# A change to a kernel

A Trainium2 kernel in Tile. Each change is traced through the code before it is run; then its result is given, and at the end why.

## The inputs

From the reference program:

~~~python
D_MODEL = 1024
BATCH = 1
SEQ = 512
DEPTH = 2
RW_HEADS = 8
RW_HEAD_DIM = 64
RW_WIDTH = RW_HEADS * RW_HEAD_DIM
RW_DECAY_RANK = 64
RW_ICLR_RANK = 64
RW_GATE_RANK = 128
RW_COLS = 3 * RW_WIDTH + RW_DECAY_RANK + RW_ICLR_RANK + RW_GATE_RANK
RW_GN_EPS = 64e-5
RET_HEADS = 4
RET_QK_DIM = 64
RET_V_DIM = 128
RET_QK_WIDTH = RET_HEADS * RET_QK_DIM
RET_V_WIDTH = RET_HEADS * RET_V_DIM
RET_COLS = 2 * RET_QK_WIDTH + 2 * RET_V_WIDTH
RET_CHUNK = 128
ROPE_BASE = 10000.0
SG_GROUPS = 4
SG_CHUNK = 128
SG_WIDTH = 512
SG_GROUP_DIM = SG_WIDTH // SG_GROUPS
SG_COLS = 2 * SG_WIDTH
N_BRANCH = 3
BRANCH_WIDTH = 512
GATE_COLS = N_BRANCH * D_MODEL
IN_COLS = RW_COLS + RET_COLS + SG_COLS + GATE_COLS
D_FF = 2816
CONV_WIDTH = 3
EPS = 1e-6
kernel_name = "hybrid_rwkv7_retention_sgu_gated_merge"
~~~

The reference program's inputs, by name, type and shape:

~~~text
x: float32 [1, 512, 1024]
norm1_g: float32 [2, 1024]
w_in: float32 [2, 1024, 7424]
rw_mu: float32 [2, 1792]
rw_w0: float32 [2, 512]
rw_w_up: float32 [2, 64, 512]
rw_a0: float32 [2, 512]
rw_a_up: float32 [2, 64, 512]
rw_g_up: float32 [2, 128, 512]
rw_k_k: float32 [2, 512]
rw_k_a: float32 [2, 512]
rw_r_k: float32 [2, 8, 64]
rw_lnx_g: float32 [2, 8, 64]
rw_lnx_b: float32 [2, 8, 64]
sg_ln_g: float32 [2, 512]
sg_ln_b: float32 [2, 512]
sg_w_s: float32 [2, 4, 128, 128]
sg_b: float32 [2, 4, 128]
w_branch: float32 [2, 3, 512, 1024]
w_out: float32 [2, 1024, 1024]
norm2_g: float32 [2, 1024]
ffn_w_up: float32 [2, 1024, 5632]
ffn_conv_w: float32 [2, 3, 5632]
ffn_conv_b: float32 [2, 5632]
ffn_w_down: float32 [2, 2816, 1024]
final_g: float32 [1024]
~~~

## The kernel

This version passes the check below. Parts that the changes do not touch are left out, as marked.

~~~python
import math
from contextlib import ExitStack
import numpy as np
import concourse.bass as bass
from concourse import mybir
F32 = mybir.dt.float32
F32R = mybir.dt.float32r
AF = mybir.ActivationFunctionType
ALU = mybir.AluOpType
AX = mybir.AxisListType
ADD, SUB, MUL, POW, MAX = ALU.add, ALU.subtract, ALU.mult, ALU.pow, ALU.max
L = 2
D = 1024
S = 512
NC = 4
# ... lines 16 to 21 stand in the diff
for _n, _w in (("n1", 8), ("mu", 14), ("kk", 4), ("ka", 4), ("a0", 4), ("rk", 4), ("lg", 4), ("lb", 4),
               ("n2", 8), ("cw0", 44), ("cw1", 44), ("cw2", 44), ("cb", 44), ("fg", 8)):
    PC[_n] = _o
    _o += _w
NPC = _o
CC = {}
_o = 0
for _n, _w in (("ident", 128), ("mstr", 128), ("mmix", 384), ("tri", 128), ("trx", 128), ("bones", 128),
               ("ones", 128), ("bones2", 2), ("rmask", 512), ("kdec", 4), ("rdec", 2), ("mhalf", 32)):
    CC[_n] = _o
    _o += _w
NCC = _o
class Emit:
    def __init__(self, ctx, tc, a):
# ... lines 36 to 46 stand in the diff
    def nm(self, s):
        self.cnt += 1
        return f"{s}_{self.cnt}"
    def u(self, shape=(128, 512), dt=F32, n="u"):
        return self.up.tile(list(shape), dt, name=self.nm(n), tag="u")
    def acc(self, shape=(128, 512)):
# ... lines 53 to 73 stand in the diff
    def mm3(self, ps, w, x, start, stop):
        (wh, wl), (xh, xl) = w, x
        mm = self.nc.tensor.matmul
# ... lines 77 to 101 stand in the diff
                    o = pss[c // 2][:, c % 2, :]
                    ts = slice(c * 128, c * 128 + 128)
                    first = k == 0 and c % 2 == 0
                    nc.tensor.matmul(o, xl[:, ts], wh[:, ws], start=first, stop=False, skip_group_check=True)
# ... lines 106 to 126 stand in the diff
        nc.gpsimd.tensor_tensor(rs, ms, self.c("mhalf")[:, 0:4], op=POW)
        dg = self.u((128, 4, 128), n="dg")
        for c in range(NC):
# ... lines 130 to 144 stand in the diff
        return self.con[:, CC[n]:end]
    def p(self, n, j):
        return self.pc[:, PC[n] + j:PC[n] + j + 1]
# ... lines 148 to 188 stand in the diff
        cols = {}
        omu = self.small((128, 14), "omu")
        V.tensor_scalar(omu, self.pc[:, PC["mu"]:PC["mu"] + 14], -1.0, 1.0, op0=MUL, op1=ADD)
        ha0 = self.small((128, 4), "ha0")
        V.tensor_scalar(ha0, self.pc[:, PC["a0"]:PC["a0"] + 4], 0.5, None, op0=MUL)
        hka = self.small((128, 4), "hka")
# ... lines 195 to 238 stand in the diff
            f = self.small((128, 4), "f", bufs=10)
            V.reciprocal(f[:, 0:3], Eex[:, 128:512:128])
            V.tensor_tensor(f[:, 0:3], f[:, 0:3], Ein[:, 127:511:128], op=MUL)
# ... lines 242 to 283 stand in the diff
                for hh in range(2):
                    ks = slice(64 * hh, 64 * hh + 64)
                    T.matmul(pms[hh][:, c, :], bt[ks, cs], at[ks, cs], start=True, stop=True)
# ... lines 287 to 293 stand in the diff
        St = [None] * 4
        yT = []
        for c in range(NC):
# ... lines 297 to 306 stand in the diff
                    ks = slice(64 * hh, 64 * hh + 64)
                    pm = self.sm((128, 3, 128))
# ... lines 309 to 330 stand in the diff
                    T.matmul(py[:, ms], Rt[m][:, cs], St[m], start=True, stop=False, skip_group_check=True)
                for hh in range(2):
                    vs = slice(64 * hh, 64 * hh + 64)
                    o = py[:, m * 128 + 64 * hh:m * 128 + 64 * hh + 64]
# ... lines 335 to 357 stand in the diff
            V.tensor_scalar(s2, s2, 1.0 / 64, 64e-5, op0=MUL, op1=ADD)
            rs = self.small((128, 8), "rs8")
# ... lines 360 to 383 stand in the diff
        for b in range(4):
            P = slice(32 * b, 32 * b + 32)
            V.transpose(NS[P, :, :], MT[P, :, 32 * b:32 * b + 32].rearrange("p u t -> p t u"))
        for k in range(31):
            r, c = 31 - k, k + 1
            tmp = TMP[:, :r * c].rearrange("p (r c) -> p r c", c=c)
            V.tensor_tensor(tmp, NS[:, k + 1:, k:k + 1].to_broadcast([128, r, c]),
                            TS[:, k:k + 1, :c].to_broadcast([128, r, c]), op=MUL)
            V.tensor_tensor(TS[:, k + 1:, :c], TS[:, k + 1:, :c], tmp, op=ADD)
# ... lines 393 to 399 stand in the diff
            gs = slice(8 * g, 8 * g + 8)
            z = self.sm((128, 8, 32))
# ... lines 402 to 408 stand in the diff
            for i, u in enumerate(us):
                for q in (0, 64):
                    T.matmul(pt[q:q + 32, i, :], zs[q + 32:q + 64, i, :], MT[q + 32:q + 64, u, q + 32:q + 64], start=True, stop=True)
            for q in (0, 64):
                A.copy(MT[q:q + 32, gs, q + 32:q + 64], pt[q:q + 32])
# ... lines 414 to 425 stand in the diff
                T.matmul(pt[:, i, :], Z[64:128, i, :], MT[64:128, u, 64:128], start=True, stop=True)
# ... lines 427 to 443 stand in the diff
                ov = o.rearrange("p c (h e d) -> p (c h) e d", e=2, d=32)
                b = self.u((128, 8, 2, 32), n="rb_")
                V.tensor_tensor(ov, src, Cc.unsqueeze(2).to_broadcast([128, 8, 2, 32]), op=MUL)
                V.tensor_tensor(b[:, :, 0, :], src[:, :, 1, :], Ss, op=MUL)
                V.tensor_tensor(b[:, :, 1, :], src[:, :, 0, :], Ss, op=MUL)
                V.tensor_tensor(ov[:, :, 0, :], ov[:, :, 0, :], b[:, :, 0, :], op=SUB)
                V.tensor_tensor(ov[:, :, 1, :], ov[:, :, 1, :], b[:, :, 1, :], op=ADD)
                ro.append(o)
                if blk == 1:
                    kk = self.u((128, 2, 256), n="kd")
                    V.tensor_tensor(kk.rearrange("p c (h d) -> p c h d", d=64), o.rearrange("p c (h d) -> p c h d", d=64),
                                    self.c("kdec").unsqueeze(1).unsqueeze(3).to_broadcast([128, 2, 4, 64]), op=MUL)
# ... lines 456 to 468 stand in the diff
            pss = self.blkT(l, 18 + 2 * b)
# ... lines 470 to 500 stand in the diff
                Rn = self.small((128, 2, 128), "R")
                if c == 0:
                    V.tensor_copy(Rn, pk)
                else:
# ... lines 505 to 549 stand in the diff
            mv = self.small((128, 2), "bmv")
            V.bn_aggr(mv, st)
            ve = self.small((128, 1), "bve")
            V.tensor_scalar(ve, mv[:, 1:2], 1e-6, None, op0=ADD)
            rs = self.small((128, 1), "brs")
            nc.gpsimd.tensor_tensor(rs, ve, self.c("mhalf")[:, 0:1], op=POW)
# ... lines 556 to 637 stand in the diff
            A.activation(th, g, AF.Tanh, scale=0.5)
            V.scalar_tensor_tensor(th, th, 1.0, g, op0=ADD, op1=MUL)
            V.tensor_tensor(th, th, v, op=MUL)
            hi, lo = at(), at()
            A.copy(hi, th)
# ... lines 643 to 660 stand in the diff
                xd.append(d)
        return out, xd
_INV_FREQ = [float.fromhex(s) for s in (
    "0x1.0000000000000p+0 0x1.7c65c60000000p-1 0x1.1a9f260000000p-1 0x1.a3f4960000000p-2 "
    "0x1.3803020000000p-2 0x1.cfa0800000000p-3 0x1.5875480000000p-3 0x1.ffd7080000000p-4 "
    "0x1.7c47540000000p-4 0x1.1a88860000000p-4 0x1.a3d2fc0000000p-5 0x1.37ea0a0000000p-5 "
# ... lines 667 to 670 left out
    "0x1.ff5c2c0000000p-13 0x1.7bec160000000p-13 0x1.1a44b60000000p-13 0x1.a36e2e0000000p-14").split()]
def _constants():
    i = np.arange(128)
    con = {}
    con["ident"] = np.eye(128)
# ... lines 676 to 678 left out
    con["mmix"] = np.concatenate([lt, le, le], 1)
    mid = (i[:, None] <= 63) * np.ones((128, 128))
    con["tri"] = le - mid
    con["trx"] = lt - mid
    con["bones"] = ((i[:, None] // 64) == (i[None, :] // 64)).astype(np.float64)
    con["ones"] = np.ones((128, 128))
    con["bones2"] = ((i[:, None] // 64) == np.arange(2)[None]).astype(np.float64)
    lg = np.log(1.0 - 2.0 ** (-5.0 - np.arange(4))).astype(np.float32).astype(np.float64)
    rm = le[:, None, :] * np.exp(-(i[:, None, None] + 1.0) * lg[None, :, None]) * 0.125
    con["rmask"] = rm[:, [0, 2, 1, 3]].reshape(128, 512)
    con["kdec"] = np.exp((127.0 - i[:, None]) * lg[None]) * 0.125
    con["rdec"] = np.exp(128.0 * lg)[2 * np.arange(2)[None] + i[:, None] // 64]
    con["mhalf"] = np.full((128, 32), -0.5)
    c = np.concatenate([con[n] for n in CC], 1).astype(np.float32)
    ang = np.arange(S, dtype=np.float32)[:, None] * np.asarray(_INV_FREQ, np.float32)[None]
    cs = np.stack([np.cos(ang.astype(np.float64)), np.sin(ang.astype(np.float64))], 0)
    qd = np.exp((np.arange(S) % 128 + 1.0)[:, None] * lg[None])
    q = cs[:, :, None, :] * qd[None, :, :, None]
    k = np.repeat(cs[:, :, None, :], 4, 2)
    rot = np.concatenate([q, k], 0).reshape(4, 4, 128, 128).transpose(2, 0, 1, 3)
    return c, np.ascontiguousarray(rot).astype(np.float32)
def _chunks(w):
    K, N = w.shape
    return w.reshape(K // 128, 128, N // 128, 128).transpose(2, 1, 0, 3).reshape(N // 128, 128, K)
# ... lines 703 to 706 left out
def _layout(i):
    wall, wdn, pcols = [], [], []
    for l in range(L):
# ... lines 710 to 713 left out
        for j in range(2):
            parts.append(_tblock(w[:, RWC + 256 * j:RWC + 256 * j + 256]))
        for j in range(2):
            wv = w[:, RWC + 512 + 512 * j:RWC + 1024 + 512 * j].reshape(D, 4, 128)
            for e in range(2):
                parts.append(_tblock(wv[:, [e, e + 2]].reshape(D, 256)))
# ... lines 720 to 733 left out
        pcols.append(np.concatenate([_cols(c[n]) for n in PC], 1))
# ... lines 735 to 758 left out
~~~

## The check

Each version is built for the chip and then run in the instruction-level simulator with its race detector on. The run must end, and the outputs must be finite and agree with the reference within bounds. A version can fail by a data race, a semaphore race, a deadlock, NaN or inf, wrong values, a read of memory that it has not written, or a refusal by the build. The simulator fills memory that was never written with NaN and refuses most reads of bytes that still belong to an earlier tile. Tile gives a tile its slot at its first write; tiles of one tag take their slots in the order in which the code first writes them, while other ready work may be reordered; a deadlock over slots is found when the kernel is built.

## Change 1, to the kernel above

~~~diff
--- before.py
+++ after.py
@@ -16,6 +16,7 @@
 NFF = 22
 DFF = 2816
 RWC, RETC, SGC = 1792, 1536, 1024
+NU, NR, NFP = 36, 29, 18
 EXP_HALF = math.exp(-0.5)
 PC = {}
 _o = 0
@@ -36,11 +37,13 @@
         self.tc, self.nc, self.a = tc, tc.nc, a
         tp = lambda n, b, **k: ctx.enter_context(tc.tile_pool(name=n, bufs=b, **k))
         self.cp = tp("cp", 1)
-        self.wp = tp("wp", 3)
-        self.up = tp("up", 61)
+        self.wp = tp("wp", 4)
+        self.up = tp("up", NU)
+        self.rg = tp("rg", NR)
         self.sp = tp("sp", 2)
         self.pa = tp("pa", 3, space=bass.MemoryType.PSUM)
-        self.ps = tp("ps", 4, space=bass.MemoryType.PSUM)
+        self.ps = tp("ps", 3, space=bass.MemoryType.PSUM)
+        self.pf = tp("pf", 1, space=bass.MemoryType.PSUM)
         self.py = tp("py", 1, space=bass.MemoryType.PSUM)
         self.dp = tp("dp", 1, space=bass.MemoryType.DRAM)
         self.cnt = 0
@@ -53,21 +56,28 @@
         return self.pa.tile(list(shape), F32, name=self.nm("acc"), tag="acc")
     def sm(self, shape=(128, 512)):
         return self.ps.tile(list(shape), F32, name=self.nm("sm"), tag="sm")
+    def fs(self, shape=(128, 512)):
+        return self.pf.tile(list(shape), F32, name=self.nm("fs"), tag="fs")
     def small(self, shape, n="s", bufs=None):
         kw = {} if bufs is None else {"bufs": bufs}
         return self.sp.tile(list(shape), F32, name=self.nm(n), tag=n, **kw)
-    def wunit(self, src, n=1024):
+    def rw(self, shape, n, bufs):
+        return self.rwp.tile(list(shape), F32, name=self.nm(n), tag=n, bufs=bufs)
+    def r(self, shape=(128, 512), dt=F32, n="r"):
+        return self.rg.tile(list(shape), dt, name=self.nm(n), tag="r")
+    def wunit(self, src, n=512):
         nc = self.nc
-        raw = self.wp.tile([128, 1024], F32, name=self.nm("wr"), tag="wr")
-        hi = self.wp.tile([128, 1024], F32R, name=self.nm("wh"), tag="wh")
-        lo = self.wp.tile([128, 1024], F32R, name=self.nm("wl"), tag="wl")
+        raw = self.wp.tile([128, 512], F32, name=self.nm("wr"), tag="wr")
+        hi = self.wp.tile([128, 512], F32R, name=self.nm("wh"), tag="wh")
+        lo = self.wp.tile([128, 512], F32R, name=self.nm("wl"), tag="wl")
         with self.tc.high_priority():
             nc.sync.dma_start(raw[:, :n], src)
             nc.scalar.copy(hi[:, :n], raw[:, :n])
             nc.vector.tensor_tensor(lo[:, :n], raw[:, :n], hi[:, :n], op=SUB)
         return hi, lo
-    def split(self, src):
-        hi, lo = self.u(dt=F32R, n="hi"), self.u(dt=F32R, n="lo")
+    def split(self, src, al=None):
+        al = al or self.u
+        hi, lo = al(dt=F32R, n="hi"), al(dt=F32R, n="lo")
         self.nc.scalar.copy(hi, src)
         self.nc.vector.tensor_tensor(lo, src, hi, op=SUB)
         return hi, lo
@@ -77,25 +87,26 @@
         mm(ps, wh, xl, start=start, stop=False)
         mm(ps, wh, xh, start=False, stop=False)
         mm(ps, wl, xh, start=False, stop=stop)
-    def matF(self, ps, units, xs):
-        k = 0
-        for hi, lo, off, nk in units:
+    def matF(self, ps, src, xs):
+        K = len(xs)
+        for k0 in range(0, K, 4):
+            nk = min(4, K - k0)
+            hi, lo = self.wunit(src[:, k0 * 128:(k0 + nk) * 128], nk * 128)
             for j in range(nk):
-                sl = slice(off + j * 128, off + j * 128 + 128)
-                self.mm3(ps, (hi[:, sl], lo[:, sl]), xs[k], k == 0, k == len(xs) - 1)
-                k += 1
+                k = k0 + j
+                sl = slice(j * 128, j * 128 + 128)
+                self.mm3(ps, (hi[:, sl], lo[:, sl]), xs[k], k == 0, k == K - 1)
     def colF(self, l, idx):
-        hi, lo = self.wunit(self.a["wall"][l, idx])
         ps = self.acc()
-        self.matF(ps, [(hi, lo, 0, 8)], self.h)
+        self.matF(ps, self.a["wall"][l, idx], self.h)
         return ps
     def blkT(self, l, idx):
         nc = self.nc
         pss = [self.acc((128, 2, 256)), self.acc((128, 2, 256))]
-        for q in range(2):
-            wh, wl = self.wunit(self.a["wall"][l, idx + q])
-            for j in range(4):
-                k = 4 * q + j
+        for q in range(4):
+            wh, wl = self.wunit(self.a["wall"][l, idx + q // 2][:, (q % 2) * 512:(q % 2) * 512 + 512])
+            for j in range(2):
+                k = 2 * q + j
                 xh, xl = self.h[k]
                 ws = slice(j * 256, j * 256 + 256)
                 for c in range(NC):
@@ -106,21 +117,27 @@
                     nc.tensor.matmul(o, xh[:, ts], wh[:, ws], start=False, stop=False, skip_group_check=True)
                     nc.tensor.matmul(o, xh[:, ts], wl[:, ws], start=False, stop=k == 7, skip_group_check=True)
         return pss
-    def rstd_bcast(self, x):
+    def norm_add(self, st, xj, gname=None):
         nc, V = self.nc, self.nc.vector
-        accq = None
-        for j in range(8):
-            sq = self.u(n="sq")
-            nc.scalar.activation(sq, x[j], AF.Square)
-            if accq is None:
-                accq = sq
-            else:
-                n = self.u(n="sqa")
-                V.tensor_tensor(n, accq, sq, op=ADD)
-                accq = n
+        j = len(st["z"])
+        if gname is not None:
+            z = self.u(n="z")
+            V.tensor_scalar(z, xj, self.p(gname, j), None, op0=MUL)
+            st["z"].append(self.split(z))
+        else:
+            st["z"].append(None)
+        sq = self.u(n="sq")
+        nc.scalar.activation(sq, xj, AF.Square)
+        if st["acc"] is not None:
+            V.tensor_tensor(sq, st["acc"], sq, op=ADD)
+        st["acc"] = sq
+    def norm_new(self):
+        return {"z": [], "acc": None}
+    def norm_end(self, st):
+        nc, V = self.nc, self.nc.vector
         pt = self.sm((128, 4))
         for c in range(NC):
-            nc.tensor.matmul(pt[:, c:c + 1], accq[:, c * 128:c * 128 + 128], self.c("ones")[:, 0:1], start=True, stop=True)
+            nc.tensor.matmul(pt[:, c:c + 1], st["acc"][:, c * 128:c * 128 + 128], self.c("ones")[:, 0:1], start=True, stop=True)
         ms = self.small((128, 4), "ms")
         V.tensor_scalar(ms, pt, 1.0 / D, 1e-6, op0=MUL, op1=ADD)
         rs = self.small((128, 4), "rs")
@@ -130,15 +147,10 @@
             V.tensor_scalar(dg[:, c, :], self.c("ident"), rs[:, c:c + 1], None, op0=MUL)
         pb = self.sm()
         nc.tensor.matmul(pb, self.c("ones"), dg.rearrange("p c t -> p (c t)"), start=True, stop=True)
-        return pb
-    def norm(self, x, gname):
-        pb = self.rstd_bcast(x)
-        out = []
-        for j in range(8):
-            t = self.u(n="hn")
-            self.nc.vector.scalar_tensor_tensor(t, x[j], self.p(gname, j), pb, op0=MUL, op1=MUL)
-            out.append(self.split(t))
-        return out
+        rb = self.small((128, 512), "rsF", bufs=1)
+        nc.scalar.copy(rb, pb)
+        self.rsT, self.rsF = rs, rb
+        self.h = st["z"]
     def c(self, n):
         i = list(CC).index(n)
         end = list(CC.values())[i + 1] if i + 1 < len(CC) else NCC
@@ -148,41 +160,44 @@
     def run(self):
         nc, tc, a, V = self.nc, self.tc, self.a, self.nc.vector
         self.con = self.cp.tile([128, NCC], F32, name="con")
-        x = []
+        self.load_pc(0)
+        st = self.norm_new()
         for j in range(8):
             t = self.u(n="x")
             nc.sync.dma_start(t, a["xT"][:, j, :])
-            x.append(t)
+            self.norm_add(st, t, "n1")
         nc.scalar.dma_start(self.con, a["con"])
         xd = [a["xT"][:, j, :] for j in range(8)]
         for l in range(L):
-            self.l = l
-            self.pc = self.sp.tile([128, NPC], F32, name=self.nm("pc"), tag="pc")
-            nc.scalar.dma_start(self.pc, a["pcols"][l])
-            self.h = self.norm(x, "n1")
-            merged = self.mixer(l)
-            x = self.wout(l, merged, xd)
-            h2 = self.norm(x, "n2")
-            act = self.ffn_up(l, h2)
-            x, xd = self.ffn_down(l, act, x)
+            self.norm_end(st)
+            mg = self.mixer(l)
+            st = self.norm_new()
+            x = self.wout(l, mg, xd, st)
+            self.norm_end(st)
+            act = self.ffn_up(l)
+            st = self.norm_new()
+            x, xd = self.ffn_down(l, act, x, st)
             self.rp.__exit__(None, None, None)
-        pb = self.rstd_bcast(x)
+        self.norm_end(st)
         for j in range(8):
             t = self.u(n="o")
-            V.scalar_tensor_tensor(t, x[j], self.p("fg", j), pb, op0=MUL, op1=MUL)
+            V.scalar_tensor_tensor(t, x[j], self.p("fg", j), self.rsF, op0=MUL, op1=MUL)
             nc.sync.dma_start(a["out"][:, j, :], t)
+    def load_pc(self, l):
+        self.pc = self.sp.tile([128, NPC], F32, name=self.nm("pc"), tag="pc")
+        self.nc.scalar.dma_start(self.pc, self.a["pcols"][l])
     def mixer(self, l):
         with self.tc.tile_pool(name=f"rw{l}", bufs=1) as rp:
             self.rwp = rp
             yrw = self.rwkv(l)
-            yret = self.retention(l)
-            mg = self.merge(l, 1, yret, None)
-            ysg = self.sgu(l)
-            mg = self.merge(l, 2, ysg, mg)
+            for _ in self.retention(l):
+                pass
+            for _ in self.sgu(l):
+                pass
+            mg = self.merge(l, 1, self.yret, None)
+            mg = self.merge(l, 2, self.ysg, mg)
             th = self.gate(l, 0)
-            mg = self.merge(l, 0, yrw, mg, th)
-            out = [self.split(t) for t in mg]
-        return out
+            return self.merge(l, 0, yrw, mg, th)
     def rwkv(self, l):
         nc, V, A, a = self.nc, self.nc.vector, self.nc.scalar, self.a
         T = nc.tensor
@@ -195,44 +210,46 @@
         V.tensor_scalar(hka, self.pc[:, PC["ka"]:PC["ka"] + 4], 0.5, None, op0=MUL)
         oka = self.small((128, 4), "oka")
         V.tensor_scalar(oka, self.pc[:, PC["ka"]:PC["ka"] + 4], -0.5, 1.0, op0=MUL, op1=ADD)
-        wup = self.u((65, 512), n="wup")
+        wup = self.r((65, 512))
         nc.scalar.dma_start(wup, a["wup1"][l])
-        aup = self.u(n="aup")
+        aup = self.r()
         nc.scalar.dma_start(aup[64:128, :], a["aup"][l])
-        gup = self.u(n="gup")
-        nc.scalar.dma_start(gup, a["gup"][l])
         def col(m):
             ps = self.colF(l, m)
-            t = self.u(n="rwc")
-            A.activation(t, ps, AF.Identity, scale=omu[:, m:m + 1])
-            V.scalar_tensor_tensor(t[:, 1:], ps[:, :511], self.p("mu", m), t[:, 1:], op0=MUL, op1=ADD)
+            p = self.r(n="rwp")
+            V.tensor_tensor(p, ps, self.rsF, op=MUL)
+            t = self.r(n="rwc")
+            A.activation(t, p, AF.Identity, scale=omu[:, m:m + 1])
+            V.scalar_tensor_tensor(t[:, 1:], p[:, :511], self.p("mu", m), t[:, 1:], op0=MUL, op1=ADD)
             return t
         wa = col(12)
-        tw = self.u((65, 512), n="tw")
+        tw = self.r((65, 512), n="tw")
         V.memset(tw[64:65, :], 1.0)
         A.activation(tw[0:64, :], wa[0:64, :], AF.Tanh)
         ldT = []
         for c in range(NC):
             ps = self.sm()
             T.matmul(ps, tw[0:65, c * 128:c * 128 + 128], wup, start=True, stop=True)
-            t = self.u(n="ld")
+            t = self.r(n="ld")
             A.activation(t, ps, AF.Tanh, scale=0.5)
             V.tensor_scalar(t, t, -0.5 * EXP_HALF, -0.5 * EXP_HALF, op0=MUL, op1=ADD)
             ldT.append(t)
         MT = self.rwp.tile([128, 32, 128], F32, name=self.nm("MT"))
         At, Rt, Bt, Kt, Vf, bv, fs = [], [], [], [], [], [], []
-        for m in range(4):
-            k = col(4 + m)
-            r = col(m)
-            v = col(8 + m)
-            Vf.append(v)
+        kc, rc = [], []
+        def cols3(m):
+            kc.append(col(4 + m))
+            rc.append(col(m))
+            Vf.append(col(8 + m))
+        def prep(m):
+            k, r, v = kc[m], rc[m], Vf[m]
             psi, psx = self.sm(), self.sm()
             for c in range(NC):
                 cs = slice(c * 128, c * 128 + 128)
                 lw = ldT[c][:, m * 128:m * 128 + 128]
                 T.matmul(psi[:, cs], lw, self.c("tri"), start=True, stop=True)
                 T.matmul(psx[:, cs], lw, self.c("trx"), start=True, stop=True)
-            Ein, Eout, Eex = self.u(n="ei"), self.u(n="eo"), self.u(n="ee")
+            Ein, Eout, Eex = self.r(n="ei"), self.r(n="eo"), self.r(n="ee")
             A.activation(Ein, psi, AF.Exp)
             A.activation(Eout, psi, AF.Exp, scale=-1.0)
             A.activation(Eex, psx, AF.Exp)
@@ -242,42 +259,27 @@
             fs.append(f)
             psa = self.sm()
             T.matmul(psa, aup[64:128, m * 128:m * 128 + 128], wa[64:128, :], start=True, stop=True)
-            tha = self.u(n="tha")
+            tha = self.r(n="tha")
             A.activation(tha, psa, AF.Tanh, scale=0.5, bias=ha0[:, m:m + 1])
-            sqk = self.u(n="sqk")
-            A.activation(sqk, k, AF.Square, scale=self.p("kk", m))
+            kkn = self.r(n="kkn")
+            A.activation(kkn, k, AF.Square, scale=self.p("kk", m))
             pn = self.sm((128, 4, 2))
             for c in range(NC):
-                T.matmul(pn[:, c, :], sqk[:, c * 128:c * 128 + 128], self.c("bones2"), start=True, stop=True)
+                T.matmul(pn[:, c, :], kkn[:, c * 128:c * 128 + 128], self.c("bones2"), start=True, stop=True)
             nn = self.small((128, 4, 2), "nn")
             V.tensor_scalar(nn, pn, 1e-24, None, op0=MAX)
             rn = self.small((128, 4, 2), "rn")
             nc.gpsimd.tensor_tensor(rn, nn, self.c("mhalf")[:, 0:8].rearrange("p (a b) -> p a b", b=2), op=POW)
             pr = self.sm()
+            rb = self.small((128, 4, 2, 64), "rb", bufs=1)
+            V.tensor_copy(rb, rn.unsqueeze(3).to_broadcast([128, 4, 2, 64]))
             for c in range(NC):
-                rb = self.u((128, 2, 64), n="rb")
-                V.tensor_copy(rb, rn[:, c, :].unsqueeze(2).to_broadcast([128, 2, 64]))
-                T.matmul(pr[:, c * 128:c * 128 + 128], rb.rearrange("p a b -> p (a b)"), self.c("ident"), start=True, stop=True)
-            kkn = self.u(n="kkn")
+                T.matmul(pr[:, c * 128:c * 128 + 128], rb[:, c].rearrange("p a b -> p (a b)"), self.c("ident"), start=True, stop=True)
             V.scalar_tensor_tensor(kkn, k, self.p("kk", m), pr, op0=MUL, op1=MUL)
-            at = self.u(n="At")
+            at, bt, kt, rt = Eex, kkn, Eout, Ein
             V.scalar_tensor_tensor(at, kkn, -1.0, Eex, op0=MUL, op1=MUL)
             V.scalar_tensor_tensor(kkn, tha, 1.0, kkn, op0=ADD, op1=MUL)
-            bt = self.u(n="Bt")
             V.scalar_tensor_tensor(bt, kkn, 0.5, Eout, op0=MUL, op1=MUL)
-            V.tensor_scalar(tha, tha, hka[:, m:m + 1], oka[:, m:m + 1], op0=MUL, op1=ADD)
-            kp = self.u(n="kp")
-            V.tensor_tensor(kp, k, tha, op=MUL)
-            kt = self.u(n="Kt")
-            V.tensor_tensor(kt, kp, Eout, op=MUL)
-            rt = self.u(n="Rt")
-            V.tensor_tensor(rt, r, Ein, op=MUL)
-            V.scalar_tensor_tensor(kp, r, self.p("rk", m), kp, op0=MUL, op1=MUL)
-            pbn = self.sm()
-            T.matmul(pbn, self.c("bones"), kp, start=True, stop=True)
-            b = self.u(n="bv")
-            V.tensor_tensor(b, v, pbn, op=MUL)
-            At.append(at); Rt.append(rt); Bt.append(bt); Kt.append(kt); bv.append(b)
             pms = [self.sm((128, 4, 128)) for _ in range(2)]
             for c in range(NC):
                 cs = slice(c * 128, c * 128 + 128)
@@ -287,7 +289,25 @@
             for hh in range(2):
                 u0 = 2 * m + hh
                 V.tensor_tensor(MT[:, u0:32:8, :], pms[hh], self.c("mstr").unsqueeze(1).to_broadcast([128, 4, 128]), op=MUL)
+            V.tensor_scalar(tha, tha, hka[:, m:m + 1], oka[:, m:m + 1], op0=MUL, op1=ADD)
+            kp = k
+            V.tensor_tensor(kp, k, tha, op=MUL)
+            V.tensor_tensor(kt, kp, Eout, op=MUL)
+            V.tensor_tensor(rt, r, Ein, op=MUL)
+            V.scalar_tensor_tensor(kp, r, self.p("rk", m), kp, op0=MUL, op1=MUL)
+            pbn = self.sm()
+            T.matmul(pbn, self.c("bones"), kp, start=True, stop=True)
+            V.tensor_tensor(kp, v, pbn, op=MUL)
+            At.append(at); Rt.append(rt); Bt.append(bt); Kt.append(kt); bv.append(kp)
+        cols3(0)
+        cols3(1)
+        prep(0)
+        cols3(2)
+        prep(1)
+        cols3(3)
+        prep(2)
         gd = col(13)
+        prep(3)
         A.activation(gd, gd, AF.Tanh, scale=0.5)
         V.tensor_scalar(gd, gd, 0.5, 0.5, op0=MUL, op1=ADD)
         self.solve(MT)
@@ -297,10 +317,11 @@
             cs = slice(c * 128, c * 128 + 128)
             py = self.py.tile([128, 512], F32, name=self.nm("py"), tag="py")
             for m in range(4):
+                cst = self.rw((128, 9, 128), "cs", 3)
                 pt = self.sm((128, 3, 128))
                 for i, src in enumerate((Bt[m], Kt[m], Vf[m])):
                     T.transpose(pt[:, i, :], src[:, cs], self.c("ident"))
-                tt = self.u((128, 3, 128), n="tt")
+                tt = cst[:, 0:3, :]
                 A.copy(tt, pt)
                 mats = []
                 for hh in range(2):
@@ -309,22 +330,22 @@
                     T.matmul(pm[:, 0, :], Kt[m][ks, cs], At[m][ks, cs], start=True, stop=True)
                     T.matmul(pm[:, 1, :], Kt[m][ks, cs], Rt[m][ks, cs], start=True, stop=True)
                     T.matmul(pm[:, 2, :], Bt[m][ks, cs], Rt[m][ks, cs], start=True, stop=True)
-                    mt = self.u((128, 3, 128), n="mm")
+                    mt = cst[:, 3 + 3 * hh:6 + 3 * hh, :]
                     V.tensor_tensor(mt, pm, self.c("mmix").rearrange("p (a b) -> p a b", b=128), op=MUL)
                     mats.append(mt)
-                px = self.sm((128, 128))
+                pxs = self.sm((128, 3, 128))
+                px, pu, pS = pxs[:, 0, :], pxs[:, 1, :], pxs[:, 2, :]
                 if c > 0:
                     T.matmul(px, At[m][:, cs], St[m], start=True, stop=False, skip_group_check=True)
                 for hh in range(2):
                     vs = slice(64 * hh, 64 * hh + 64)
                     T.matmul(px[:, vs], mats[hh][:, 0, :], tt[:, 2, vs], start=c == 0, stop=True, skip_group_check=True)
-                X = self.small((128, 128), "X", bufs=3)
+                X = self.rw((128, 128), "X", 3)
                 A.copy(X, px)
-                pu = self.sm((128, 128))
                 for hh in range(2):
                     vs = slice(64 * hh, 64 * hh + 64)
                     T.matmul(pu[:, vs], MT[:, c * 8 + 2 * m + hh, :], X[:, vs], start=True, stop=True)
-                Uu = self.small((128, 128), "U", bufs=3)
+                Uu = self.rw((128, 128), "U", 3)
                 A.copy(Uu, pu)
                 ms = slice(m * 128, m * 128 + 128)
                 if c > 0:
@@ -335,23 +356,22 @@
                     T.matmul(o, mats[hh][:, 1, :], tt[:, 2, vs], start=c == 0, stop=False, skip_group_check=True)
                     T.matmul(o, mats[hh][:, 2, :], Uu[:, vs], start=False, stop=True, skip_group_check=True)
                 if c < NC - 1:
-                    pS = self.sm((128, 128))
                     T.matmul(pS, tt[:, 0, :], Uu, start=True, stop=False)
                     T.matmul(pS, tt[:, 1, :], tt[:, 2, :], start=False, stop=True)
-                    Sn = self.small((128, 128), "S", bufs=6)
+                    Sn = self.rw((128, 128), "S", 6)
                     fcol = fs[m][:, c:c + 1]
                     V.scalar_tensor_tensor(Sn, pS, fcol, self.c("bones"), op0=MUL, op1=MUL)
                     if c > 0:
                         V.scalar_tensor_tensor(Sn, St[m], fcol, Sn, op0=MUL, op1=ADD)
                     St[m] = Sn
             h8 = lambda t: t.rearrange("p (h d) -> p h d", d=64)
-            y = self.u(n="y")
+            y = self.r(n="y")
             A.copy(y, py)
             s1 = self.small((128, 8), "s1")
             V.tensor_reduce(s1, h8(y), axis=AX.X, op=ADD)
             V.tensor_scalar(s1, s1, 1.0 / 64, None, op0=MUL)
             V.tensor_tensor(h8(y), h8(y), s1.unsqueeze(2).to_broadcast([128, 8, 64]), op=SUB)
-            sq = self.u(n="ysq")
+            sq = self.r(n="ysq")
             A.activation(sq, y, AF.Square)
             s2 = self.small((128, 8), "s2")
             V.tensor_reduce(s2, h8(sq), axis=AX.X, op=ADD)
@@ -360,24 +380,26 @@
             nc.gpsimd.tensor_tensor(rs, s2, self.c("mhalf")[:, 0:8], op=POW)
             V.tensor_tensor(h8(y), h8(y), rs.unsqueeze(2).to_broadcast([128, 8, 64]), op=MUL)
             yT.append(y)
+        gup = self.r()
+        nc.scalar.dma_start(gup, a["gup"][l])
         out = []
         for m in range(4):
             pt = self.sm()
             for c in range(NC):
                 T.transpose(pt[:, c * 128:c * 128 + 128], yT[c][:, m * 128:m * 128 + 128], self.c("ident"))
-            t = self.u(n="yF")
+            t = self.r(n="yF")
             A.activation(t, pt, AF.Identity, scale=self.p("lg", m), bias=self.p("lb", m))
             V.tensor_tensor(t, t, bv[m], op=ADD)
             pg = self.sm()
             T.matmul(pg, gup[:, m * 128:m * 128 + 128], gd, start=True, stop=True)
             V.tensor_tensor(t, t, pg, op=MUL)
-            out.append(self.split(t))
+            out.append(self.split(t, self.r))
         return out
     def solve(self, MT):
         nc, V, A, T = self.nc, self.nc.vector, self.nc.scalar, self.nc.tensor
         rp = self.rwp
-        NS = rp.tile([128, 32, 32], F32, name=self.nm("NS"))
-        TS = rp.tile([128, 32, 32], F32, name=self.nm("TS"))
+        NS = self.rw((128, 32, 32), "cs", 3)
+        TS = self.rw((128, 32, 32), "cs", 3)
         TMP = rp.tile([128, 256], F32, name=self.nm("TMP"))
         V.memset(TS, 0.0)
         V.memset(TS.rearrange("p t s -> p (t s)")[:, 0:1024:33], 1.0)
@@ -393,7 +415,7 @@
         for b in range(4):
             P = slice(32 * b, 32 * b + 32)
             V.transpose(MT[P, :, 32 * b:32 * b + 32].rearrange("p u t -> p t u"), TS[P, :, :])
-        TD = rp.tile([128, 32, 32], F32, name=self.nm("TD"))
+        TD = self.rw((128, 32, 32), "cs", 3)
         V.transpose(TD.rearrange("p u s -> p s u"), TS.rearrange("p t s -> p s t"))
         for g in range(4):
             us = range(8 * g, 8 * g + 8)
@@ -402,7 +424,7 @@
             for i, u in enumerate(us):
                 for q in (0, 64):
                     T.matmul(z[q + 32:q + 64, i, :], MT[q:q + 32, u, q + 32:q + 64], TD[q:q + 32, u, :], start=True, stop=True)
-            zs = self.u((128, 8, 32), n="zs")
+            zs = self.r((128, 8, 32), n="zs")
             for q in (0, 64):
                 A.copy(zs[q + 32:q + 64], z[q + 32:q + 64])
             pt = self.sm((128, 8, 32))
@@ -414,12 +436,12 @@
             pa = self.sm((64, 8, 64))
             for i, u in enumerate(us):
                 T.transpose(pa[:, i, :], MT[0:64, u, 0:64], self.c("ident")[0:64, 0:64])
-            Aa = self.u((64, 8, 64), n="Aa")
+            Aa = self.r((64, 8, 64), n="Aa")
             A.copy(Aa, pa)
             z = self.sm((128, 8, 64))
             for i, u in enumerate(us):
                 T.matmul(z[64:128, i, :], MT[0:64, u, 64:128], Aa[:, i, :], start=True, stop=True)
-            Z = self.u((128, 8, 64), n="Z")
+            Z = self.r((128, 8, 64), n="Z")
             A.copy(Z[64:128], z[64:128])
             pt = self.sm((64, 8, 64))
             for i, u in enumerate(us):
@@ -427,17 +449,20 @@
             A.copy(MT[0:64, gs, 64:128], pt)
     def retention(self, l):
         nc, V, A, T, a = self.nc, self.nc.vector, self.nc.scalar, self.nc.tensor, self.a
-        ident = self.c("ident")
+        ident, rsT = self.c("ident"), self.rsT
         qkF = []
         kd = []
         for blk in range(2):
             pss = self.blkT(l, 14 + 2 * blk)
-            tabC, tabS = self.u((128, 4, 128), n="tabC"), self.u((128, 4, 128), n="tabS")
+            tabC, tabS = self.u((128, 4, 128)), self.u((128, 4, 128))
             nc.scalar.dma_start(tabC, a["rot"][:, 2 * blk])
             nc.scalar.dma_start(tabS, a["rot"][:, 2 * blk + 1])
             ro = []
             for hf in range(2):
-                src = pss[hf].rearrange("p c (h e d) -> p (c h) e d", e=2, d=32)
+                s = self.u((128, 2, 256), n="qs")
+                for e in range(2):
+                    A.activation(s[:, e, :], pss[hf][:, e, :], AF.Identity, scale=rsT[:, 2 * hf + e:2 * hf + e + 1])
+                src = s.rearrange("p c (h e d) -> p (c h) e d", e=2, d=32)
                 Cc = tabC[:, 2 * hf:2 * hf + 2, :].rearrange("p c (h d) -> p (c h) d", d=32)
                 Ss = tabS[:, 2 * hf:2 * hf + 2, :].rearrange("p c (h d) -> p (c h) d", d=32)
                 o = self.u((128, 2, 256), n="ro")
@@ -456,13 +481,14 @@
                     kd.append(kk)
             fs = []
             for j in range(2):
-                pt = self.sm()
+                pt = self.fs()
                 for c in range(NC):
                     T.transpose(pt[:, c * 128:c * 128 + 128], ro[c // 2][:, c % 2, j * 128:j * 128 + 128], ident)
                 t = self.u(n="qkF")
                 A.copy(t, pt)
                 fs.append(t)
             qkF.append(fs)
+            yield
         qF, kF = qkF
         vt = []
         for b in range(2):
@@ -470,31 +496,59 @@
             row = []
             for hf in range(2):
                 t = self.u((128, 2, 256), n="vt")
-                A.copy(t, pss[hf])
+                for e in range(2):
+                    A.activation(t[:, e, :], pss[hf][:, e, :], AF.Identity, scale=rsT[:, 2 * hf + e:2 * hf + e + 1])
                 row.append(t)
             vt.append(row)
+        yield
         vget = lambda h, c: vt[h % 2][c // 2][:, c % 2, (h // 2) * 128:(h // 2) * 128 + 128]
-        yr = [[self.u((128, 2, 256), n="yr") for _ in range(2)] for _ in range(2)]
+        yg = []
+        for b in range(2):
+            pss = self.blkT(l, 22 + 2 * b)
+            row = []
+            for hf in range(2):
+                g = self.u((128, 2, 256), n="sgg")
+                for e in range(2):
+                    A.activation(g[:, e, :], pss[hf][:, e, :], AF.Identity, scale=rsT[:, 2 * hf + e:2 * hf + e + 1])
+                th = self.u((128, 2, 256), n="sth")
+                A.activation(th, g, AF.Tanh, scale=0.5)
+                V.scalar_tensor_tensor(g, th, 1.0, g, op0=ADD, op1=MUL)
+                row.append(g)
+            yg.append(row)
+        yield
         R = None
         for c in range(NC):
             cs = slice(c * 128, c * 128 + 128)
             scs = []
-            pSs = [self.sm((128, 2, 128)) for _ in range(2)]
-            for h in range(4):
-                ks = slice(64 * (h % 2), 64 * (h % 2) + 64)
-                T.matmul(pSs[h % 2][:, h // 2, :], kF[h // 2][ks, cs], qF[h // 2][ks, cs], start=True, stop=True)
             for e in range(2):
+                pS = self.fs((128, 2, 128))
+                ks = slice(64 * e, 64 * e + 64)
+                for j in range(2):
+                    T.matmul(pS[:, j, :], kF[j][ks, cs], qF[j][ks, cs], start=True, stop=True)
                 sc = self.u((128, 2, 128), n="sc")
-                V.tensor_tensor(sc, pSs[e], self.c("rmask")[:, 256 * e:256 * e + 256].rearrange("p (h i) -> p h i", i=128), op=MUL)
+                V.tensor_tensor(sc, pS, self.c("rmask")[:, 256 * e:256 * e + 256].rearrange("p (h i) -> p h i", i=128), op=MUL)
                 scs.append(sc)
-            pOs = [self.sm((128, 2, 128)) for _ in range(2)]
-            for h in range(4):
-                ks = slice(64 * (h % 2), 64 * (h % 2) + 64)
-                T.matmul(pOs[h % 2][:, h // 2, :], scs[h % 2][:, h // 2, :], vget(h, c), start=True, stop=c == 0)
-                if c > 0:
-                    T.matmul(pOs[h % 2][:, h // 2, :], qF[h // 2][ks, cs], R[ks, h // 2, :], start=False, stop=True)
+            for e in range(2):
+                pO = self.fs((128, 2, 128))
+                ks = slice(64 * e, 64 * e + 64)
+                for j in range(2):
+                    T.matmul(pO[:, j, :], scs[e][:, j, :], vget(2 * j + e, c), start=True, stop=c == 0)
+                    if c > 0:
+                        T.matmul(pO[:, j, :], qF[j][ks, cs], R[ks, j, :], start=False, stop=True)
+                y = self.u((128, 2, 128), n="ry")
+                A.copy(y, pO)
+                sq = self.u((128, 2, 128), n="rsq")
+                A.activation(sq, y, AF.Square)
+                ss = self.small((128, 2), "rss")
+                V.tensor_reduce(ss, sq, axis=AX.X, op=ADD)
+                V.tensor_scalar(ss, ss, 4.0 / 128, 4e-6, op0=MUL, op1=ADD)
+                rr = self.small((128, 2), "rrr")
+                nc.gpsimd.tensor_tensor(rr, ss, self.c("mhalf")[:, 0:2], op=POW)
+                for j in range(2):
+                    o = yg[e][c // 2][:, c % 2, j * 128:j * 128 + 128]
+                    V.scalar_tensor_tensor(o, y[:, j, :], rr[:, j:j + 1], o, op0=MUL, op1=MUL)
             if c < NC - 1:
-                pk = self.sm((128, 2, 128))
+                pk = self.fs((128, 2, 128))
                 for h in range(4):
                     hs = slice(64 * (h % 2), 64 * (h % 2) + 64)
                     T.matmul(pk[hs, h // 2, :], kd[c // 2][:, c % 2, h * 64:h * 64 + 64], vget(h, c), start=True, stop=True)
@@ -505,45 +559,25 @@
                     for j in range(2):
                         V.scalar_tensor_tensor(Rn[:, j, :], R[:, j, :], self.c("rdec")[:, j:j + 1], pk[:, j, :], op0=MUL, op1=ADD)
                 R = Rn
-            for e in range(2):
-                sq = self.u((128, 2, 128), n="rsq")
-                A.activation(sq, pOs[e], AF.Square)
-                ss = self.small((128, 2), "rss")
-                V.tensor_reduce(ss, sq, axis=AX.X, op=ADD)
-                V.tensor_scalar(ss, ss, 4.0 / 128, 4e-6, op0=MUL, op1=ADD)
-                rr = self.small((128, 2), "rrr")
-                nc.gpsimd.tensor_tensor(rr, ss, self.c("mhalf")[:, 0:2], op=POW)
-                V.tensor_tensor(yr[e][c // 2][:, c % 2, :].rearrange("p (h e) -> p h e", e=128), pOs[e],
-                                rr.unsqueeze(2).to_broadcast([128, 2, 128]), op=MUL)
-        for b in range(2):
-            pss = self.blkT(l, 22 + 2 * b)
-            for hf in range(2):
-                th = self.u((128, 2, 256), n="sth")
-                A.activation(th, pss[hf], AF.Tanh, scale=0.5)
-                V.scalar_tensor_tensor(th, th, 1.0, pss[hf], op0=ADD, op1=MUL)
-                V.tensor_tensor(yr[b][hf], yr[b][hf], th, op=MUL)
+            yield
         out = []
         for h in range(4):
-            pt = self.sm()
+            pt = self.fs()
             for c in range(NC):
-                T.transpose(pt[:, c * 128:c * 128 + 128], yr[h % 2][c // 2][:, c % 2, (h // 2) * 128:(h // 2) * 128 + 128], ident)
+                T.transpose(pt[:, c * 128:c * 128 + 128], yg[h % 2][c // 2][:, c % 2, (h // 2) * 128:(h // 2) * 128 + 128], ident)
             out.append(self.split(pt))
-        return out
+        self.yret = out
     def sgu(self, l):
         nc, V, A, T, a = self.nc, self.nc.vector, self.nc.scalar, self.nc.tensor, self.a
-        lg, lb = self.u(n="lng"), self.u(n="lnb")
-        nc.scalar.dma_start(lg, a["sglg"][l:l + 1, :].to_broadcast([128, 512]))
-        nc.scalar.dma_start(lb, a["sglb"][l:l + 1, :].to_broadcast([128, 512]))
-        bs = self.u((128, 4, 128), n="sbs")
-        nc.scalar.dma_start(bs.rearrange("p g i -> p (g i)"), a["sgb"][l:l + 1, :].to_broadcast([128, 512]))
-        ws = self.u((128, 4, 128), n="sws")
-        nc.scalar.dma_start(ws, a["sgw"][l])
-        V.tensor_tensor(ws, ws, self.c("mmix")[:, 128:256].unsqueeze(1).to_broadcast([128, 4, 128]), op=MUL)
         vg = [self.u(n="sgv") for _ in range(NC)]
         for b in range(2):
             pss = self.blkT(l, 30 + 2 * b)
             for c in range(NC):
-                A.activation(vg[c][:, b * 256:b * 256 + 256], pss[c // 2][:, c % 2, :], AF.Gelu)
+                A.activation(vg[c][:, b * 256:b * 256 + 256], pss[c // 2][:, c % 2, :], AF.Gelu, scale=self.rsT[:, c:c + 1])
+            yield
+        lg, lb = self.u(), self.u()
+        nc.scalar.dma_start(lg, a["sglg"][l:l + 1, :].to_broadcast([128, 512]))
+        nc.scalar.dma_start(lb, a["sglb"][l:l + 1, :].to_broadcast([128, 512]))
         for c in range(NC):
             st = self.small((128, 6), "bst")
             V.bn_stats(st, vg[c])
@@ -556,82 +590,89 @@
             V.tensor_scalar(vg[c], vg[c], mv[:, 0:1], rs[:, 0:1], op0=SUB, op1=MUL)
             V.tensor_tensor(vg[c], vg[c], lg, op=MUL)
             V.tensor_tensor(vg[c], vg[c], lb, op=ADD)
+        bs = self.u((128, 4, 128))
+        nc.scalar.dma_start(bs.rearrange("p g i -> p (g i)"), a["sgb"][l:l + 1, :].to_broadcast([128, 512]))
+        ws = self.u((128, 4, 128))
+        nc.scalar.dma_start(ws, a["sgw"][l])
+        V.tensor_tensor(ws, ws, self.c("mmix")[:, 128:256].unsqueeze(1).to_broadcast([128, 4, 128]), op=MUL)
         out = []
         for g in range(4):
             pu = self.colF(l, 26 + g)
             ug = self.u(n="sgu")
-            A.activation(ug, pu, AF.Gelu)
-            pm = self.sm((128, 4, 128))
+            V.tensor_tensor(ug, pu, self.rsF, op=MUL)
+            A.activation(ug, ug, AF.Gelu)
+            pm = self.fs((128, 4, 128))
             for c in range(NC):
                 T.matmul(pm[:, c, :], vg[c][:, g * 128:g * 128 + 128], ws[:, g, :], start=True, stop=True)
             t = self.u((128, 4, 128), n="sgm")
             V.tensor_tensor(t, pm, bs[:, g, :].unsqueeze(1).to_broadcast([128, 4, 128]), op=ADD)
             t2 = t.rearrange("p c i -> p (c i)")
             V.tensor_tensor(t2, t2, ug, op=MUL)
-            out.append(self.split(t2))
-        return out
+            out.append(self.split(t2, self.r))
+            yield
+        self.ysg = out
     def gate(self, l, br):
         out = []
         for m in range(8):
             pg = self.colF(l, 34 + br * 8 + m)
             t = self.u(n="gth")
-            self.nc.scalar.activation(t, pg, AF.Tanh, scale=0.5)
+            self.nc.vector.tensor_tensor(t, pg, self.rsF, op=MUL)
+            self.nc.scalar.activation(t, t, AF.Tanh, scale=0.5)
             out.append(t)
         return out
     def merge(self, l, br, y, mg, th=None):
         nc, V = self.nc, self.nc.vector
         out = []
-        for mp in range(4):
-            hi, lo = self.wunit(self.a["wall"][l, 58 + br * 4 + mp])
-            for j in range(2):
-                m = 2 * mp + j
-                if th is None:
-                    pg = self.colF(l, 34 + br * 8 + m)
-                    t = self.u(n="gth")
-                    nc.scalar.activation(t, pg, AF.Tanh, scale=0.5)
-                else:
-                    t = th[m]
-                ps = self.acc()
-                self.matF(ps, [(hi, lo, j * 512, 4)], y)
-                V.scalar_tensor_tensor(t, t, 1.0, ps, op0=ADD, op1=MUL)
-                if mg is not None:
-                    V.tensor_tensor(mg[m], mg[m], t, op=ADD)
-                    t = mg[m]
-                out.append(t)
+        for m in range(8):
+            if th is None:
+                pg = self.colF(l, 34 + br * 8 + m)
+                t = self.r(n="gth")
+                V.tensor_tensor(t, pg, self.rsF, op=MUL)
+                nc.scalar.activation(t, t, AF.Tanh, scale=0.5)
+            else:
+                t = th[m]
+            ps = self.acc()
+            self.matF(ps, self.a["wall"][l, 58 + br * 4 + m // 2][:, (m % 2) * 512:(m % 2) * 512 + 512], y)
+            V.scalar_tensor_tensor(t, t, 1.0, ps, op0=ADD, op1=MUL)
+            if mg is not None:
+                V.tensor_tensor(mg[m], mg[m], t, op=ADD)
+                t = mg[m]
+            out.append(t if th is None else self.split(t, self.r))
         return out
-    def wout(self, l, mg, xd):
+    def wout(self, l, mg, xd, st):
         nc, V = self.nc, self.nc.vector
         out = []
         for m in range(8):
             xi = self.u(n="xi")
             nc.sync.dma_start(xi, xd[m])
-            hi, lo = self.wunit(self.a["wall"][l, 70 + m])
             ps = self.acc()
-            self.matF(ps, [(hi, lo, 0, 8)], mg)
+            self.matF(ps, self.a["wall"][l, 70 + m], mg)
             V.scalar_tensor_tensor(xi, ps, 0.5, xi, op0=MUL, op1=ADD)
             out.append(xi)
+            self.norm_add(st, xi, "n2")
         return out
-    def ffn_up(self, l, h2):
+    def ffn_up(self, l):
         nc, V, A = self.nc, self.nc.vector, self.nc.scalar
-        self.rp = self.tc.tile_pool(name=f"ff{l}", bufs=15)
+        self.rp = self.tc.tile_pool(name=f"ff{l}", bufs=NFP)
         fp = self.rp.__enter__()
         nt = [0]
         def at():
             nt[0] += 1
-            if nt[0] <= 15:
+            if nt[0] <= NFP:
                 return fp.tile([128, 512], F32R, name=self.nm("ah"), tag="a")
-            return self.u(dt=F32R, n="ah")
+            return self.r(dt=F32R, n="ah")
         act = []
         for i in range(NFF):
             cs = []
             for j in (i, NFF + i):
-                hi, lo = self.wunit(self.a["wall"][l, 78 + 2 * i + (j >= NFF)])
                 ps = self.acc()
-                self.matF(ps, [(hi, lo, 0, 8)], h2)
+                self.matF(ps, self.a["wall"][l, 78 + 2 * i + (j >= NFF)], self.h)
+                u = self.u(n="fu")
+                V.tensor_tensor(u, ps, self.rsF, op=MUL)
                 t = self.u(n="cv")
-                A.activation(t, ps, AF.Identity, scale=self.p("cw2", j), bias=self.p("cb", j))
-                V.scalar_tensor_tensor(t[:, 1:], ps[:, :511], self.p("cw1", j), t[:, 1:], op0=MUL, op1=ADD)
-                V.scalar_tensor_tensor(t[:, 2:], ps[:, :510], self.p("cw0", j), t[:, 2:], op0=MUL, op1=ADD)
+                A.activation(t, u, AF.Identity, scale=self.p("cw2", j), bias=self.p("cb", j))
+                V.scalar_tensor_tensor(t[:, 1:], u[:, :511], self.p("cw1", j), t[:, 1:], op0=MUL, op1=ADD)
+                V.scalar_tensor_tensor(t[:, 2:], u[:, :510], self.p("cw0", j), t[:, 2:], op0=MUL, op1=ADD)
                 cs.append(t)
             g, v = cs
             th = self.u(n="fth")
@@ -643,18 +684,17 @@
             V.tensor_tensor(lo, th, hi, op=SUB)
             act.append((hi, lo))
         return act
-    def ffn_down(self, l, act, x):
+    def ffn_down(self, l, act, x, st):
         nc, V = self.nc, self.nc.vector
+        if l < L - 1:
+            self.load_pc(l + 1)
         out, xd = [], []
         for m in range(8):
-            units = []
-            for q, nk in ((0, 8), (8, 8), (16, 6)):
-                hi, lo = self.wunit(self.a["wdn"][l, m][:, q * 128:(q + nk) * 128], nk * 128)
-                units.append((hi, lo, 0, nk))
             ps = self.acc()
-            self.matF(ps, units, act)
+            self.matF(ps, self.a["wdn"][l, m], act)
             V.scalar_tensor_tensor(x[m], ps, 0.5, x[m], op0=MUL, op1=ADD)
             out.append(x[m])
+            self.norm_add(st, x[m], "n1" if l < L - 1 else None)
             if l < L - 1:
                 d = self.dp.tile([128, 512], F32, name=self.nm("xd"))
                 nc.gpsimd.dma_start(d, x[m])
~~~

### Trace

1. The hunks in order.
- Constants: NU, NR, NFP = 36, 29, 18.
- Pools: `wp` 4, `up` 36, new `rg` 29, `ps` 3, new `pf` 1.
- Helpers: `fs`, `rw`, `r`; `wunit` tiles shrink to 512 columns; `split` takes an allocator.
- `matF`/`colF`/`blkT` fetch 512-column units.
- `norm_add`/`norm_end` replace `norm`: h holds x·g, while rstd moves to `rsT` (tag "rs") and `rsF` (bufs=1).
- `run`/`mixer`: prefetching `load_pc`, generators drained in place.
- `rwkv`: r tiles, staggered `cols3`/`prep`, in-place At/Bt/Kt/Rt/bv, one `cst` tile, px/pu/pS in one bank.
- `solve`: NS, TS, TD under tag "cs".
- `retention`, `sgu`: `fs` bank, rstd scales, gate before scan.
- `gate`, `merge`, `wout`, FFN: rsF multiplies, splits in `rg`.

2. PSUM: 3+3+1+1 = 8 banks, the chip's count. Most live `acc` tiles: two in `blkT`. Most live `sm`: psi and psx, or the two pms. `fs` has one slot; does any code hold two? pS is consumed by the V multiply before the next pS, pO by `A.copy(y, pO)`, pk by the Rn ops, and pt by both reads in `split`. Generators run one after the other, so never.

3. SBUF in bytes per partition. con: 1704 columns = 6816. wp: 4·3·2048 = 24576. up: 73728. rg: 59392. sp: pc 238 columns, 960·2 = 1920; R, rsF, rb 2048 each = 6144; printed small tags about 1472; total 9536. rw pool: MT 16384, cs 3·4608 = 13824, TMP 1024, X 1536, U 1536, S 3072 = 37376; the ff pool is 36864 and is not open together with rw. Sum: 6816+24576+73728+59392+9536+37376 = 211424. The Trainium skill's SBUF page gives about 208 KiB usable; about 1,400 remain. The old total by the same sum, with its ff pool of 30720, is 36864+124928+6816+11584+30720 = 210912, so growth is 512. It fits, narrowly; left-out small tags would have to exceed about 1,400 bytes.

4. r slots: does `rwkv` exceed 29? Before prep(0): aup, wa, ldT×4 = 6, plus two column triples = 12. prep adds Ein, Eout, Eex, tha, kkn: 17. After a prep, six tiles per m remain (at, bt, kt, rt, kp=k, v); r and tha are released. prep(1): 6+6+3+3+5 = 23. cols3(3): 24, with a transient p 25. prep(2): 6+12+3+3+5 = 29, exact. `gd = col(13)`: 27+p+t = 29, then 28.

5. prep(3) seems to need 28+5 = 33. But the last readers of the four ldT tiles are the psi/psx matmuls, which precede the first write of Ein. So 24 are live there, and five more give 29. aup and wa also end at psa, before tha's first write. The excess of step 5's first count does not exist.

6. Solve: 24 tiles plus gd = 25, plus Aa or Z = 26. Scan: at c=2, 25 + y0,y1,y2 + sq = 29. At c=3, y3 gives 29, and before its first write the m loop has finished with At, Rt, Bt, Kt, Vf, so 20 drop out. Output: yT 4, bv 4, gup, gd, t and eight splits = 19.

7. Merges in r: yrw 8 + ysg 8 + mg 8 + t = 25. Merge 0 at m=7: 8+1+14+2 = 25. FFN: 44 activation tiles, 18 in ff and 26 in r; the mg splits ended in `wout`.

8. u slots (36). h takes 16. Retention block 1: at most 28. Scan: 16+qkF 4+kd 2+vt 4+yg 4+sc 2+y+sq = 34. Output: 16+4+8 = 28. sgu: 16+yret 8+vg 4+two loads+ug+t = 32. gate: 24. `wout`: 8 xi+16 splits+z+sq+acc = 27, after the old h died at the gate. FFN up: 24 plus about four. `ffn_down`: again 27. No cycle.

9. cs tag: TS, NS, TD fill 3 slots, TMP separate; all die in solve before the first cst. Each cst is used within one m. X and U have 3; S has 6 for four live states plus the new one.

10. In-place prep. f reads Eex and Ein right after the Exps, before `at` overwrites Eex and `rt` overwrites Ein. Square goes to kkn, pn reads it, then kkn is rewritten from k and pr. `bt` reads kkn and Eout elementwise at the same addresses; pms reads final bt and at. Only then does tha become its affine form, k become kp, and Eout become kt, after bt's last read of Eout. pbn reads kp before `V.tensor_tensor(kp, v, pbn)` overwrites it; that op needs pbn anyway. v and r are never altered. The values match the old ones.

11. Shared bank pxs: can a start flag destroy an open sum? The skill's PSUM page says `first_mm` clears the bank's bits, not its data. For c>0, px opens with start=True over 128 columns and the two halves add with start=False. pu starts only after X has been copied, since it reads X. pS starts after Uu, copied from pu; its second matmul follows with no start between. At c=0 the second px half clears bits of a finished half. ScalarE reads and TensorE writes to the bank are ordered through X and Uu. Closed.

12. Retention's pO: for j=0 the scs matmul starts and the R matmul adds before j=1 starts. Head 2j+e maps to `vget(2 * j + e, c)` and gate columns j·128 of block e, as the old `h % 2`, `h // 2` did. The gate is now g·(1+tanh) first, then times y·rr: the same product.

13. Norm algebra. norm_end's `pb` broadcasts rstd over partitions by token, so the feature-major results of colF take rsF. blkT results have token partitions, chunk 2·hf+e, matching `rsT[:, 2 * hf + e:...]` and sgu's `rsT[:, c:c+1]`. Token shift and convolution read p and u after the multiply, so each neighbour token carries its own rstd. Every printed `self.h` consumer is scaled: col, four blkT uses, sgu, gate, merge, FFN. The rsF rewrite waits for the mixer's readers, and none of them needs the new one.

14. Units. blkT q=3: idx+1, columns 512–1023, k=6,7; stop at k==7. wdn: 22 blocks give five units of 4 and one of 2 (256 columns, `[:, :n]`). merge: half (m%2)·512, K=4. Each reads only loaded columns.

15. Parameters. `load_pc(0)` precedes `norm_add`; con is loaded before norm_end reads it. In `ffn_down` at l=0, `load_pc(1)` precedes the n1 use for layer 1 and follows all layer-0 uses. Final `fg` reads layer 1's pc. The last norm stores None in z and nothing reads it. merge 0 returns pairs, as `wout` expects.

16. Operand legality: GpSimd ops take SBUF only; activation scales are [128,1] SBUF; rb is fully written by one broadcast copy before the `rb[:, c]` matmuls. aup and Z are read only on the partitions written.

17. Weighing: no fault was found. The tightest places are the exact 29 r slots in prep(2), prep(3), `gd = col(13)` and scan c=2, and the roughly 1,400 spare bytes. The riskiest new access is Ein's first write in prep(3), closed by the `T.matmul(psx[:, cs], lw, ...)` reads that end ldT just before it. The forecast is a pass, with residual doubt on unseen small tags.

Verdict before the run: it passes the check (chance of passing: 87 in 100).

### Result

The version passed the check.

## Why change 1 passed

A near version deadlocked:

~~~text
DeadlockException: Deadlock detected!
Tile kp_233_968 (needed by I-969, InstTensorTensor from kernel.py::298) is waiting for a slot of tag 'r' of pool 'rg' (bufs=29); all of that tag's slots are held by ee_131_538, ee_176_730, ee_221_922, ei_129_536, ei_174_728, ei_219_920, eo_130_537, eo_175_729, eo_220_921, kkn_135_549, kkn_180_741, kkn_225_933, kp_143_584, kp_188_776, ld_65_255, ld_67_260, ld_69_265, ld_71_270, r_53_206, rwc_126_523, rwc_153_631, rwc_162_673, rwc_171_715, rwc_198_823, rwc_207_865, rwc_216_907, rwc_62_247, rwc_99_397, tha_224_931.
[cut]
~~~

From that version to this one (the hunks that bear on the fault; 3 others are left out):

~~~diff
--- before.py
+++ after.py
@@ -295,5 +291,5 @@
                 V.tensor_tensor(MT[:, u0:32:8, :], pms[hh], self.c("mstr").unsqueeze(1).to_broadcast([128, 4, 128]), op=MUL)
             V.tensor_scalar(tha, tha, hka[:, m:m + 1], oka[:, m:m + 1], op0=MUL, op1=ADD)
-            kp = self.r(n="kp")
+            kp = k
             V.tensor_tensor(kp, k, tha, op=MUL)
             V.tensor_tensor(kt, kp, Eout, op=MUL)
~~~

One of the tightest places is `prep(2)`. When kp's first write comes, pool `rg` holds:
- `ldT` 4, `aup` and `wa`: 6
- m=0 and m=1, each At, Bt, Kt, Rt, bonus tile and v: 12
- the m=2 and m=3 column triples: 6
- Ein, Eout, Eex, kkn and tha of m=2: 5

That makes 29 of 29. `kp = k` keeps it right: `V.tensor_tensor(kp, k, tha, op=MUL)` writes into a tile already held.

The near version had `kp = self.r(n="kp")`, a thirtieth tile. Its message shows the same 29 holders: three each of ee, ei, eo and kkn, two kp, four ld, `r_53_206`, nine rwc and `tha_224_931`, with `kp_233_968` waiting. k and tha are read by the waiting instruction itself. The ld tiles, `aup` and `wa` still have readers in `prep(3)`, and the m=3 columns their first use there. The other tiles are needed later too, and none of these last readers can run ahead, since each waits for kp's result or for a `sm` or `r` tile first written after it, so no slot can come free.

The rule, from the task's statement of Tile and the message: a tile takes its slot at its first write, and a new one waits while all of that tag's slots are held, until one of those tiles has had its last access. Overwriting k is sound because kkn has already been computed from it, and only kp's values are wanted afterwards. The retention, sgu and merge edits come after this point and do not free slots here.

On a chip. No chip run of this version is shown, and a pass in the simulator leaves that open.

The trace in hindsight. Step 4 decided it: "6+12+3+3+5 = 29, exact", with `kp=k` counted once; step 10 showed that the overwrite is safe.

Step 5 is false in "five more give 29". Ein, Eout and Eex bring 24 to 27; `aup` and `wa` end at psa, leaving 25; tha and kkn make 27.

Step 17 repeats this with "exact 29 r slots in prep(2), prep(3)". It also picks Ein's first write in `prep(3)` as riskiest, though at most 28 tiles are held there, 24 once the psx matmuls have ended `ldT`, so at least one slot is free. The riskiest write was kp in `prep(2)`.

Step 6's "At c=3, y3 gives 29" still counts the 20 tiles that its own next clause drops before that write; bv 4, gd and y0 to y3 make 9.

Step 3's "about 1472" covers the printed small tags only; the pass settles that the pools fit.

To carry over. When tiles move into a pool sized to an exact count, list the holders at every first write of the fullest trip. Where the count equals bufs, check that the next result is written into a held tile whose old value has no remaining reader, or into a tile of another tag, or that some held tile's last access can finish without that result.
